# A change to a kernel

A Trainium2 kernel in raw Bass. Each change is traced through the code before it is run; then its result is given, and at the end why.

## The inputs

From the reference program:

~~~python
D_MODEL = 2048
BATCH = 1
SEQ = 256
DEPTH = 2
DEC_BATCH = 8
DEC_SEQ = 4
PAST_LEN = 2048
PAGE_SIZE = 128
N_MIXERS = 2
N_A_LAYERS = (DEPTH + 1) // 2
N_B_LAYERS = DEPTH // 2
A_HEADS = 8
A_DK = D_MODEL // (2 * A_HEADS)
A_DV = D_MODEL // A_HEADS
A_CHUNK = 64
B_EXPAND = 2
B_DINNER = B_EXPAND * D_MODEL
B_HEADDIM = 64
B_HEADS = B_DINNER // B_HEADDIM
B_GROUPS = 8
B_DSTATE = 128
B_DCONV = 4
B_CONV_DIM = B_DINNER + 2 * B_GROUPS * B_DSTATE
B_CHUNK = 128
D_FF = 5632
FFN_CONV = 3
EPS = 1e-6
kernel_name = 'hybrid_mlstm_mamba2_convffn_step'
F32 = jnp.float32
_drawn_inputs = setup_inputs
def setup_inputs(seed: int = 0) -> dict:
    key = jax.random.key(seed)
    ks = iter(jax.random.split(key, 48))
    def nrm(shape, scale):
        return scale * jax.random.normal(next(ks), shape, F32)
    a_cols = 2 * A_HEADS * A_DK + 2 * A_HEADS * A_DV + 2 * A_HEADS
    b_cols = B_DINNER + B_CONV_DIM + B_HEADS
    i_bias = nrm((N_A_LAYERS, A_HEADS), 0.1)
    f_bias = jnp.linspace(3.0, 6.0, A_HEADS, dtype=F32)[None] + nrm((N_A_LAYERS, A_HEADS), 0.1)
    dt0 = jnp.exp(jax.random.uniform(next(ks), (N_B_LAYERS, B_HEADS), F32, math.log(1e-3), math.log(1e-1)))
    b_dt_bias = dt0 + jnp.log(-jnp.expm1(-dt0))
    b_A_log = jnp.log(jax.random.uniform(next(ks), (N_B_LAYERS, B_HEADS), F32, 1.0, 16.0))
    return {
        'x_prompt': nrm((BATCH, SEQ, D_MODEL), 1.0),
        'x_sample': nrm((DEC_BATCH, DEC_SEQ, D_MODEL), 1.0),
        'state_mlstm_C': nrm((N_A_LAYERS, DEC_BATCH, A_HEADS, A_DK, A_DV), 0.3),
        'state_mlstm_n': nrm((N_A_LAYERS, DEC_BATCH, A_HEADS, A_DK), 0.3),
        'state_mlstm_m': nrm((N_A_LAYERS, DEC_BATCH, A_HEADS), 1.0),
        'state_ssm': nrm((N_B_LAYERS, DEC_BATCH, B_HEADS, B_HEADDIM, B_DSTATE), 0.5),
        'state_ssm_conv': nrm((N_B_LAYERS, DEC_BATCH, B_DCONV - 1, B_CONV_DIM), 1.0),
        'state_ffn_conv': nrm((DEPTH, DEC_BATCH, FFN_CONV - 1, 2 * D_FF), 1.0),
        'norm_mix': 1.0 + nrm((DEPTH, D_MODEL), 0.05),
        'norm_ffn': 1.0 + nrm((DEPTH, D_MODEL), 0.05),
        'norm_final': 1.0 + nrm((D_MODEL,), 0.05),
        'a_w_in': nrm((N_A_LAYERS, D_MODEL, a_cols), D_MODEL ** -0.5),
        'a_b_if': jnp.concatenate([i_bias, f_bias], axis=-1),
        'a_w_out': nrm((N_A_LAYERS, A_HEADS * A_DV, D_MODEL), (A_HEADS * A_DV) ** -0.5),
        'b_w_in': nrm((N_B_LAYERS, D_MODEL, b_cols), D_MODEL ** -0.5),
        'b_conv_w': nrm((N_B_LAYERS, B_DCONV, B_CONV_DIM), B_DCONV ** -0.5),
        'b_conv_b': nrm((N_B_LAYERS, B_CONV_DIM), 0.02),
        'b_dt_bias': b_dt_bias,
        'b_A_log': b_A_log,
        'b_D': 1.0 + nrm((N_B_LAYERS, B_HEADS), 0.1),
        'b_norm_w': 1.0 + nrm((N_B_LAYERS, B_DINNER), 0.05),
        'b_w_out': nrm((N_B_LAYERS, B_DINNER, D_MODEL), B_DINNER ** -0.5),
        'f_w_up': nrm((DEPTH, D_MODEL, 2 * D_FF), D_MODEL ** -0.5),
        'f_conv_w': nrm((DEPTH, FFN_CONV, 2 * D_FF), FFN_CONV ** -0.5),
        'f_conv_b': nrm((DEPTH, 2 * D_FF), 0.02),
        'f_w_down': nrm((DEPTH, D_FF, D_MODEL), D_FF ** -0.5),
    }
def setup_inputs(seed=0):
    import zlib
    import numpy as np
    out = dict(_drawn_inputs(seed))
    spreads = {}
    factors = {'f_conv_b': 3.875}
    for name, (base, spread) in spreads.items():
        noise = np.random.default_rng([zlib.crc32(name.encode()), seed]).standard_normal(out[name].shape)
        drawn = base * np.exp(spread * noise) if base else spread * noise
        out[name] = __import__('jax').numpy.asarray(drawn.astype(out[name].dtype))
    for name, factor in factors.items():
        out[name] = (out[name] * factor).astype(out[name].dtype)
    return out
~~~

## The kernel

This version passes the check below. Parts that the changes do not touch are left out, as marked.

~~~python
from contextlib import ExitStack
import numpy as np
import concourse.bass as bass
from concourse import mybir
F32 = mybir.dt.float32
F32R = mybir.dt.float32r
ACT = mybir.ActivationFunctionType
ALU = mybir.AluOpType
P = 128
D_MODEL = 2048
KT = D_MODEL // P
TP, NB, SL = 256, 8, 4
TS = NB * SL
T = TP + TS
A_HEADS, A_DK, A_DV = 8, 128, 256
# ... lines 16 to 59 left out
class Count:
    def __init__(self, base, *terms):
        self.base, self.terms = base, terms
    def plus(self, n):
        return Count(self.base + n, *self.terms)
    def times(self, n):
        return Count(self.base * n, *[(r, s * n) for r, s in self.terms])
# ... lines 67 to 73 left out
    def value(self):
# ... lines 75 to 78 left out
def wait(eng, sem, count):
    if isinstance(count, int):
        count = Count(count)
    if count.base <= 0:
        return
    eng.wait_ge(sem, count.value)
# ... lines 85 to 98 left out
def trunk(nc, d, o):
    with ExitStack() as ctx:
        def sb(name, shape, dt=F32, stack=ctx):
            return stack.enter_context(nc.sbuf_tensor(name, shape, dt))
# ... lines 103 to 127 left out
        with ExitStack() as st:
            ones = sb("ones", [P, P], F32, st)
            seg_drop = sb("seg_drop", [8, T], F32, st)
            a_small = sb("a_small", [8, 2 + NB], F32, st)
            a_out_hi = sb("a_out_hi", [P, KT, T], F32R, st)
            a_out_lo = sb("a_out_lo", [P, KT, T], F32R, st)
            a_io = sb("a_io", [P, 2, 6, T], F32, st)
            a_c = sb("a_c", [P, 2, NB, A_DV], F32, st)
            a_cp = sb("a_cp", [P, A_DV], F32, st)
            a_n = sb("a_n", [P, A_HEADS, NB], F32, st)
            a_nnew = sb("a_nnew", [P, A_HEADS, 1 + NB], F32, st)
            a_mnew = sb("a_mnew", [8, 1 + NB], F32, st)
            a_rows = sb("a_rows", [P, 9, T], F32, st)
            a_pick = sb("a_pick", [P, 8], F32, st)
            a_two = sb("a_two", [P, 2, T + TS], F32R, st)
            a_acol = sb("a_acol", [P, 8, 3], F32, st)
            a_wcol = sb("a_wcol", [P, 8, 3], F32, st)
            a_sel = sb("a_sel", [P, P], F32R, st)
            a_dec = sb("a_dec", [P, SC], F32, st)
# ... lines 147 to 155 stand in the diff
        with ExitStack() as st:
            act_hi = sb("act_hi", [P, FH, T], F32R, st)
            act_lo = sb("act_lo", [P, FH, T], F32R, st)
            f_old = sb("f_old", [P, 2 * FT, NB * 2], F32, st)
            f_new = sb("f_new", [P, 2 * FT, (1 + NB) * 2], F32, st)
            f_pad = sb("f_pad", [P, 4, FP], F32, st)
            f_u = sb("f_u", [P, 4, FP], F32, st)
            f_act = sb("f_act", [P, 2, T], F32, st)
        BP = 3 + TP + NB * (3 + SL)
        with ExitStack() as st:
            b_out_hi = sb("b_out_hi", [P, KT, T], F32R, st)
            b_out_lo = sb("b_out_lo", [P, KT, T], F32R, st)
            b_io = sb("b_io", [P, 2, 10, T], F32, st)
            b_sT = sb("b_sT", [P, NB, P], F32, st)
            b_s = sb("b_s", [P, NB, P], F32, st)
            b_sp = sb("b_sp", [P, P], F32, st)
            b_old = sb("b_old", [P, 6, NB * 3], F32, st)
            b_new = sb("b_new", [P, 6, (1 + NB) * 3], F32, st)
            b_pad = sb("b_pad", [P, 2, BP], F32, st)
            b_u = sb("b_u", [P, BP], F32, st)
            b_rows = sb("b_rows", [P, 3, T], F32, st)
            b_nac2 = sb("b_nac2", [P, T], F32R, st)
            b_amp = sb("b_amp", [64, 1], F32, st)
            b_fade = sb("b_fade", [P, 32, NB], F32, st)
            b_eas = sb("b_eas", [P, 64], F32, st)
            b_nac = sb("b_nac", [P, B_GROUPS, 3, 8], F32, st)
            b_dtc = sb("b_dtc", [P, B_GROUPS, 3, 8], F32, st)
            b_end = sb("b_end", [P, B_GROUPS, 3, 8], F32, st)
            b_sel = sb("b_sel", [P, 2, P], F32R, st)
# ... lines 185 to 193 stand in the diff
        a_qm = a_rows[:, 0, :].rearrange("p (b x) -> p b x", x=TS + SL)
        a_qm_of = [a_rows[:, 0, TS * b:TS * (b + 1)] for b in range(NB)]
        a_ys = a_rows[:, 1, 0:A_DV]
        a_nq = a_sum[:, P:P + TS]
        b_tmp = b_xdt[0:64, 0:2, 0:T]
        b_ea4 = b_xdt[0:64, 0, 0:P].rearrange("p (j t) -> p j t", j=4)
        b_spread = b_xdt[0:64, 1, 0:64 * NB]
        b_cm = b_rows[:, 1, :].rearrange("p (b x) -> p b x", x=TS + SL)
        b_cm_of = [b_rows[:, 1, TS * b:TS * (b + 1)] for b in range(NB)]
        b_ys = b_rows[:, 2, 0:P]
        b_th = work[:, :, :].rearrange("p a t -> p (a t)")[:, 0:BP]
        ps = ctx.enter_context(nc.psum_tensor("ps", [P, 8, 512], F32))
        M0, M1, M2, M3 = 4, 5, 6, 7
        raw_landed = [sem("raw_landed0"), sem("raw_landed1")]
        w_high, w_low, front_done, chunk_done, proj_taken, res_added = map(sem, (
            "w_high", "w_low", "front_done", "chunk_done", "proj_taken", "res_added"))
        consts_in, norm_w_in, y_weighted, y_ready, y_stored = map(sem, (
            "consts_in", "norm_w_in", "y_weighted", "y_ready", "y_stored"))
        x_in = [sem(f"x_in{n}") for n in range(4)]
# ... lines 213 to 242 left out
        gb_faded, gb_spread, b_cmr, b_yraw, b_ysr, b_gsum = map(sem, (
            "gb_faded", "gb_spread", "b_cmr", "b_yraw", "b_ysr", "b_gsum"))
        b_yst, b_decayed, b_sadd, b_spr, b_yg, b_gsq, b_gms, b_groot, b_gn, b_ghi, b_glo = map(sem, (
            "b_yst", "b_decayed", "b_sadd", "b_spr", "b_yg", "b_gsq", "b_gms", "b_groot", "b_gn", "b_ghi",
            "b_glo"))
        b_s_in, b_sT_in, b_s_out, b_sp_out, b_steps, b_xhigh, b_xlow, b_blow = map(sem, (
            "b_s_in", "b_sT_in", "b_s_out", "b_sp_out", "b_steps", "b_xhigh", "b_xlow", "b_blow"))
# ... lines 250 to 261 left out
        def _(sp):
# ... lines 263 to 299 left out
            def b_in(u, c):
                for j, t in enumerate(B_SLOTS):
                    load(c.plus(j), d["wb_in"][u.times(10).plus(t).value], CH)
            def b_out(part, c):
                with sp.Fori(0, C_PART // 2) as i:
                    for j in range(2):
                        load(c.plus(j).add(i, 2), d["wb_out"][part.times(C_PART).plus(j).add(i, 2).value], CH)
# ... lines 307 to 325 left out
        def _(pe):
# ... lines 327 to 344 left out
            def mm(out, lhs, rhs, start=True, stop=True):
                return nc.tensor.matmul(out, lhs, rhs, start=start, stop=stop, skip_group_check=True)
# ... lines 347 to 349 left out
            def norm(k):
                wait(pe, sq_added, KT * (k + 1))
                mm(ps[:, M0, 0:T], mean_mat[:], sumsq[:]).then_inc(mean_ready, 1)
            def first_project(c, bank, k):
                gemm(c, bank, hn_hi, hn_lo, range(KT), each=lambda t: wait(pe, hn_lo_ready, k * KT + t + 1))
            def score_blocks(bank, keys, queries):
                mm(ps[:, bank, 0:TP], keys[:, 0:P], queries[:, 0:TP])
                mm(ps[:, bank, TP:TP + P], keys[:, P:TP], queries[:, P:TP])
                return mm(ps[0:TS, bank, TP + P:SC], keys[:, TP:T], queries[:, TP:T])
# ... lines 359 to 370 left out
            def a_mix(u, p, j):
                q, k, v0, v1 = (a_io[:, p, n, :] for n in range(4))
                if j == 0:
# ... lines 374 to 378 left out
                    mm(ps[:, M1, 0:T + TS], a_sel[:], a_two[:, 0, :]).then_inc(a_scores, 1)
                    turn_blocks(M2, k)
                    turn_blocks(M3, v0).then_inc(a_kv0, 1)
                if j == 1:
# ... lines 383 to 385 left out
                    mm(ps[:, M3, 0:T], a_sel[:], a_two[:, 1, 0:T]).then_inc(a_v1, 1)
                if j == 2:
# ... lines 388 to 390 left out
                    for b in range(NB):
                        g = b % 4
                        m = mm(ps[TS * g:TS * (g + 1), M3, 0:A_DV], a_qm_of[b], a_c[:, p, b, :], b < 4, b >= 4)
                    m.then_inc(a_yraw, 1)
                    for e in range(2):
                        ec = slice(e * P, (e + 1) * P)
                        mm(ps[:, M0 + e, 0:TP], a_vt[:, 0, ec], a_prob[:, 0:TP], True, False)
                        mm(ps[:, M0 + e, P:TP], a_vt[:, 1, ec], a_prob[:, TP:TP + P], False, False)
                        mm(ps[:, M0 + e, TP:T], a_vt[:, 2, ec], a_prob[:, TP + P:SC], False, False)
                    wait(pe, a_summed, u.plus(1))
                    mm(ps[:, M2, 0:P], ones[:], a_prob[:, 0:P])
                    mm(ps[:, M2, P:T], ones[:], a_sum[:])
                    wait(pe, a_ysr, u.plus(1))
                    for e in range(2):
                        m = mm(ps[:, M0 + e, TP:T], a_ys[:, e * P:(e + 1) * P], fold[:], False, True)
                    m.then_inc(a_num, 1)
                if j == 3:
                    wait(pe, a_htmp, u.plus(1).times(2))
                    wait(pe, a_vmask, u.plus(1))
                    mm(ps[:, M3, 0:A_DV + 1], a_kw[:, 0, :], a_vt[:, 0, :], True, False)
                    mm(ps[:, M3, 0:A_DV + 1], a_kw[:, 1, :], a_vt[:, 1, :], False, True)
                    mm(ps[:, M3, A_DV + 1:A_DV + 1 + NB], a_kw[:, 2, :], in_batch[:])
                    for n in range(3):
                        mm(ps[:, M0 + n, :], a_k3[:], a_vm[:, 2 * n:2 * n + 2, :]).then_inc(a_cupd, 1)
                if j == 4:
                    wait(pe, a_cadd, u.times(4).plus(1))
                    mm(ps[:, M0, :], a_k3[:], a_vm[:, 6:8, :]).then_inc(a_cupd, 1)
# ... lines 418 to 484 left out
                    pe.sem_inc(pe_passed, 1)
                    down_four(h, 0, FIRST_DOWN)
                    with pe.Fori(0, KT // 4 - 1) as i:
                        down_four(h, i + 1, DOWN)
                up_four(0, 0, True)
                half(0, 1)
                half(1, 0)
            ffn(0, C_F0, N_F0, EA_F0, ED_F0, 1)
            first_project(Count(C_BGATE), (N_BIN - 1) % 4, 2)
            norm(2)
            def gate_columns_b():
                pe.wait_ge(gb_rows, 1)
                for n, row in enumerate((0, 1, 2)):
                    for b in range(3):
                        w = P if b < 2 else TS
                        m = nc.tensor.transpose(ps[0:w, M1 if n < 2 else M2, 192 * (n % 2) + 64 * b:192 * (n % 2) + 64 * b + 64],
                                                b_rows[0:64, row, b * P:b * P + w], ident[0:64, 0:64])
                pe.wait_ge(gb_faded, 1)
# ... lines 503 to 508 stand in the diff
                    wait(pe, b_silu, u.plus(1).times(6))
                    wait(pe, b_groot, u)
                    wait(pe, b_ysr, u.times(4))
                    wait(pe, b_sadd, u.times(8))
                    wait(pe, b_spr, u.times(4))
                    score_blocks(M0, bT, cT)
                    turn_blocks(M1, bT)
                    for k in range(4):
                        turn(ps[:, M2, k * P:(k + 1) * P], b_io[:, p, 2 + k, 0:P])
                        m = turn(ps[:, M3, k * P:(k + 1) * P], b_io[:, p, 2 + k, P:TP])
                    m.then_inc(b_cbx, 1)
                if j in (1, 3, 5, 7):
                    k = (j - 1) // 2
                    if j == 1:
                        wait(pe, b_xt_out, u.plus(1))
                        for n in range(4):
                            m = turn(ps[0:TS, M2, n * P:(n + 1) * P], b_io[:, p, 2 + n, TP:T])
                        m.then_inc(b_xs, 1)
                        wait(pe, b_cbx_out, u.plus(1))
                    else:
                        wait(pe, b_sadd, u.times(8).plus(2 * k))
# ... lines 530 to 542 stand in the diff
                    wait(pe, b_xs_out, u.plus(1))
                    wait(pe, b_yg, u.times(4).plus(k))
                    wait(pe, b_ysr, u.times(4).plus(k + 1))
                    halves = [(slice(64 * e, 64 * (e + 1)), slice(k * P + 64 * e, k * P + 64 * (e + 1))) for e in range(2)]
                    for e, (rows, hc) in enumerate(halves):
                        mm(ps[rows, M2, 0:TP], b_xdt[:, 0, hc], b_dec[:, e, 0:TP], True, False)
                    for e, (rows, hc) in enumerate(halves):
# ... lines 550 to 555 stand in the diff
                    wait(pe, b_spr, u.times(4).plus(k))
                    for half in range(2):
                        mm(ps[:, M0 + half, :], b_x3[:], b_bm[:, 4 * half:4 * half + 4, :])
                    mm(ps[:, M3, 0:P], b_xw[:, 0, :], b_bt[:, 0, :], True, False)
                    mm(ps[:, M3, 0:P], b_xw[:, 1, :], b_bt[:, 1, :], False, True).then_inc(b_yst, 1)
                if j == 9:
                    wait(pe, b_gsum, u.plus(1).times(2))
                    wait(pe, b_yg, u.plus(1).times(4))
                    mm(ps[:, M2, 0:T], mean_mat[:], b_io[:, p, 2, :], True, False)
                    wait(pe, b_gsq, u.plus(1).times(4))
                    mm(ps[:, M2, 0:T], mean_mat[:], b_io[:, p, 5, :], False, True).then_inc(b_gms, 1)
            def b_group(u, p, c, mixed, outs=None):
                for j in range(10):
                    if outs is not None:
                        wait(pe, proj_taken, u.times(10).plus(EA_BIN + j - 1))
                        gemm(c.plus(in_place(p, j)), 2 + j % 2, hn_hi, hn_lo, range(KT))
                        if j == 1:
                            wait(pe, proj_taken, u.times(10).plus(EA_BIN))
                        if with_out(p, j):
# ... lines 575 to 625 left out
            mm(ps[:, M0, 0:T], mean_mat[:], sumsq[:], True, False)
            wait(pe, squared, 5 * KT)
            mm(ps[:, M0, 0:T], mean_mat[:], work[:, 1, :], False, True).then_inc(mean_ready, 1)
        @block.scalar
        def _(act):
# ... lines 631 to 648 left out
            def new_tile(buf, t, added, sq, k):
                wait(act, res_added, added)
                wait(act, sq_added, sq.plus(-1))
                A(work[:, buf, :], x[:, t.value, :], ACT.Square).then_inc(squared, 1)
                if k == 4:
                    at = t.value
                    w = norm_w[:, 4, at:at + 1] if isinstance(at, int) else norm_w[:, 4, bass.ds(at, 1)]
                    A(x[:, at, :], x[:, at, :], ACT.Copy, scale=w).then_inc(y_weighted, 1)
                elif k is not None:
                    input_high(k, t.value)
# ... lines 659 to 734 left out
            def a_mix(u, p, j):
                h = u.value
                if j == 1:
# ... lines 738 to 744 left out
                    for n in range(2):
                        A(a_k3[n * TS:(n + 1) * TS, :], ps[0:TS, M2, 2 * P:3 * P], ACT.Copy, scale=a_wcol[0:TS, h, 2:3])
                    for n in (0, 2):
                        A(a_v3[n * TS:(n + 1) * TS, 0:P], ps[0:TS, M3, 2 * P:3 * P], ACT.Copy)
                    A(a_vt[:, 0:2, 0:P], ps[:, M3, 0:2 * P].rearrange("p (b e) -> p b e", b=2), ACT.Copy)
                    A(a_vt[0:TS, 2, 0:P], ps[0:TS, M3, 2 * P:3 * P], ACT.Copy).then_inc(a_kv0_tok, 1)
                    wait(act, a_dlog, u.plus(1))
                    A(a_dec[:], a_dec[:], ACT.Exp, scale=-1.0).then_inc(a_dexp, 1)
                if j == 2:
# ... lines 754 to 757 left out
                    for n in (0, 2):
                        A(a_v3[n * TS:(n + 1) * TS, P:2 * P], ps[0:TS, M2, 2 * P:3 * P], ACT.Copy)
                    A(a_em[:], ps[:, M3, 0:T], ACT.Exp, scale=-1.0).then_inc(a_v1_tok, 1)
                if j == 3:
                    for e in range(2):
                        wait(act, a_htmp, u.times(2).plus(e + 1))
                        A(a_out_hi[:, u.times(2).plus(e).value, :], a_h[:, e, :], ACT.Copy).then_inc(a_hhi, 1)
                if j == 4:
                    wait(act, a_cupd, u.times(4).plus(1))
                    wait(act, a_cp_out, u.times(16))
                    A(a_nnew[:, h, 0:1], ps[:, M3, A_DV:A_DV + 1], ACT.Copy)
                    A(a_cp[:], ps[:, M3, 0:A_DV], ACT.Copy).then_inc(a_cp_ready, 1)
# ... lines 770 to 791 left out
            def ffn(layer, c0, ea0, ed0, k):
                first = 2 * FT * layer
                def half(h):
                    last = layer == 1 and h == 1
                    def pair(i, par, first_pair=False):
                        m = Count(first // 2 + par).add(h, FH).add(i, 2)
                        for j in range(2):
# ... lines 799 to 811 left out
                            w = lambda tap: f_conv[:, layer, n.value, tap:tap + 1]
# ... lines 813 to 815 left out
                        A(act_hi[:, Count(par).add(i, 2).value, :], f_act[:, par, :], ACT.Copy).then_inc(f_ahi, 1)
# ... lines 817 to 829 left out
            def gates_b(j):
# ... lines 831 to 839 left out
                if j == 6:
# ... lines 841 to 843 left out
                    A(b_ea4, b_rows[0:64, 0, TP:T].unsqueeze(1).to_broadcast([64, 4, TS]), ACT.Exp,
                      scale=-1.0).then_inc(gb_faded, 1)
            def gate_columns_b():
# ... lines 847 to 854 left out
                for e in range(2):
                    rows = slice(64 * e, 64 * (e + 1))
                    m = A(b_fade[rows, :, :], ps[rows, M3, :].rearrange("p (m e b) -> p e m b", e=2, b=NB)[:, e, :, :],
# ... lines 858 to 860 left out
            def b_first_tap(u, p, slot):
# ... lines 862 to 864 left out
                if j < 6:
                    wait(act, b_silu, n)
                    w = lambda tap: b_conv[:, n.value, tap:tap + 1]
# ... lines 868 to 878 left out
            def samples_high(n):
                wait(act, b_xwr, n.plus(1))
                A(b_x3[0:TS, :], b_xw[0:TS, 2, :], ACT.Copy)
                A(b_x3[TS:2 * TS, :], b_xw[0:TS, 2, :], ACT.Copy).then_inc(b_xhigh, 1)
            def b_mix(u, p, j):
                if j == 1:
# ... lines 885 to 891 left out
                    for n in (0, 2):
                        A(b_b3[n * TS:(n + 1) * TS, :], ps[0:TS, M1, 2 * P:3 * P], ACT.Copy)
                    A(b_bt[0:TS, 2, :], ps[0:TS, M1, 2 * P:3 * P], ACT.Copy).then_inc(b_cbx_out, 1)
                if j in (2, 4, 6, 8):
                    k = (j - 2) // 2
                    n = u.times(4).plus(k)
                    wait(act, b_yraw, n.plus(1))
                    wait(act, b_yst, n.times(2))
                    for e in range(2):
                        head = n.times(2).plus(e).value
                        col = slice(head, head + 1) if isinstance(head, int) else bass.ds(head, 1)
                        m = A(b_ys[:, 64 * e:64 * (e + 1)], ps[:, M3, P + 64 * e:P + 64 * (e + 1)], ACT.Copy, scale=b_eas[:, col])
# ... lines 904 to 908 left out
                if j in (3, 5, 7, 9):
# ... lines 910 to 913 left out
                    A(b_sp[:], ps[:, M3, 0:P], ACT.Copy).then_inc(b_spr, 1)
# ... lines 915 to 963 left out
        def _(dve):
            own = Own(dve, dve_own)
            V = nc.vector
            STT, TT, TS_ = V.scalar_tensor_tensor, V.tensor_tensor, V.tensor_scalar
# ... lines 968 to 979 left out
            def norm(k, between=None):
# ... lines 981 to 983 left out
                V.reciprocal(rstd[:], rstd[:]).then_inc(rstd_ready, 1)
                wait(dve, rstd_ready, k + 1)
            def input_low(k, t):
                wait(dve, hn_hi_ready, t.plus(KT * k + 1))
                t = t.value
                w = norm_w[:, k, t:t + 1] if isinstance(t, int) else norm_w[:, k, bass.ds(t, 1)]
                STT(hn_lo[:, t, :], x[:, t, :], w, hn_hi[:, t, :].bitcast(F32), ALU.mult, ALU.subtract).then_inc(hn_lo_ready, 1)
            def down(c0, n0, last=False, k=None):
                def four(i, tail, order=DOWN):
                    for n, (j, q) in enumerate(order):
                        ahead = tail and j == 3
                        if q == 1:
                            wait(dve, chunk_done, c0.plus(n + 1).add(i, 8))
                            t = Count(j).add(i, 4).value
# ... lines 998 to 1006 left out
            def out_chunk(c, n0, m, t, k=None, then=None):
                front(c.plus(2))
                wait(dve, chunk_done, c.plus(1))
                for e in range(2):
                    xt = x[:, t.plus(e).value, :]
# ... lines 1012 to 1024 left out
                cols = slice(n * PART, (n + 1) * PART)
                TT(w_lo[:, c, cols], w_raw[:, c, cols], w_hi[:, c, cols].bitcast(F32),
                   ALU.subtract).then_inc(w_low if n % 2 else part_low, 1)
            for n in range(4):
                split_part(0, n)
                if n == 0:
                    dve.wait_ge(norm_w_in, 16)
                for t in range(4 * n, 4 * n + 4):
                    input_low(0, Count(t))
            for n in range(4):
                split_part(1, n)
            split(Count(2))
            dve.wait_ge(consts_in, N_CONSTS)
            own.link(TT(fold[:], ident[:, 0:TS], ident[:, TS:2 * TS], ALU.add))
            own.link(TT(fold[:], fold[:], ident[:, 2 * TS:3 * TS], ALU.add))
            TT(fold[:], fold[:], ident[:, 3 * TS:P], ALU.add)
            TT(a_pick[:], ident[:, 0:8], ident[:, TS:TS + 8], ALU.add).then_inc(picks_ready, 1)
            V.memset(in_batch[3 * TS:P, :], 0.0)
            V.memset(a_vt[:, 2, 0:A_DV], 0.0)
# ... lines 1044 to 1049 stand in the diff
            m0 = a_small[:, 2:2 + NB]
            def gates(j):
                if j == 0:
                    dve.wait_ge(ga_exp, 1)
                    TS_(row(2), row(3), 1.0, None, ALU.add).then_inc(ga_onep, 1)
                    dve.wait_ge(ga_onep, 1)
                    own.link(TS_(row(5), row(2), -1.0, None, ALU.add))
                    own.link(TT(row(5), row(3), row(5), ALU.subtract))
                    own.link(V.reciprocal(row(6), row(2)))
                    own.link(TT(row(5), row(5), row(6), ALU.mult))
                if j == 1:
                    dve.wait_ge(ga_ln, 1)
                    own.link(TT(row(4), row(4), row(5), ALU.add))
                    own.link(STT(row(1), row(1), 0.0, row(4), ALU.min, ALU.subtract))
                    own.link(V.tensor_tensor_scan(row(3), seg_keep[0:8, :], row(1), 0.0, ALU.mult, ALU.add))
                    own.link(TT(row(4), row(0), row(3), ALU.subtract))
                if j == 5:
                    dve.wait_ge(ga_high, 2)
                    high = a_two[0:8].bitcast(F32)
# ... lines 1069 to 1071 left out
                if j == 2:
                    own.link(V.tensor_copy(row(2), row(4)))
                    own.mark(TS_(a_rows[0:8, 2, 0:1], a_rows[0:8, 4, 0:1], 0.0, None, ALU.max))
                    own.link(TT(packed(row(2))[:, :, 0], packed(row(4))[:, :, 0], m0, ALU.max))
                    own.link(V.tensor_tensor_scan(row(5), seg_drop[:], row(2), 0.0, ALU.add, ALU.max))
                    own.link(TT(row(7), row(3), row(5), ALU.add))
                    TS_(a_rows[0:8, 6, 0:TP], a_rows[0:8, 4, 0:TP], a_rows[0:8, 5, TP - 1:TP], None, ALU.subtract)
                    m_end = packed(row(5))[:, :, SL - 1:SL].to_broadcast([8, NB, SL])
                    TT(packed(row(6)), packed(row(4)), m_end, ALU.subtract)
                    TT(packed(row(8)), m0.unsqueeze(2).to_broadcast([8, NB, SL]), packed(row(5)), ALU.subtract)
                    V.tensor_copy(a_mnew[:, 0:1], a_rows[0:8, 7, TP - 1:TP])
                    V.tensor_copy(a_mnew[:, 1:], packed(row(7))[:, :, SL - 1]).then_inc(ga_logs, 1)
# ... lines 1084 to 1087 left out
            def a_mix(u, p, j):
                h = u.value
                q = a_io[:, p, 0, TP:T]
                if j == 1:
# ... lines 1092 to 1097 left out
                    a_link(u, 1, V.tensor_copy(a_wi[:], ps[:, M1, T:T + TS]))
                    by_batch = lambda t: t.rearrange("p (b l) -> p b l", l=SL)
                    a_link(u, 2, TT(a_qm[:, :, 0:SL], by_batch(q), by_batch(a_wi[:]), ALU.mult))
                    TT(by_batch(a_nq), a_qm[:, :, 0:SL], a_n[:, h, :].unsqueeze(2).to_broadcast([P, NB, SL]), ALU.mult)
# ... lines 1102 to 1107 left out
                if j == 2:
                    wait(dve, a_v1_tok, u.plus(1))
                    TT(a_k3[2 * TS:3 * TS, :], a_kw[0:TS, 2, :], a_k3[0:TS, :].bitcast(F32), ALU.subtract)
                    TT(a_v3[TS:2 * TS, :], a_vt[0:TS, 2, 0:A_DV], a_v3[0:TS, :].bitcast(F32), ALU.subtract).then_inc(a_klow, 1)
                    wait(dve, a_otanh, u.times(2).plus(2))
                    a_link(u, 3, TS_(a_io[:, p, 4:6, :], a_io[:, p, 4:6, :], 0.5, 0.5, ALU.mult, ALU.add))
                if j == 3:
# ... lines 1115 to 1118 left out
                    a_link(u, 6, V.reciprocal(a_em[:], a_em[:]))
                    a_link(u, 7, TT(a_io[:, p, 4:6, :], a_io[:, p, 4:6, :], a_em[:].unsqueeze(1).to_broadcast([P, 2, T]), ALU.mult))
                    for e in range(2):
                        TT(a_h[:, e, :], ps[:, M0 + e, 0:T], a_io[:, p, 4 + e, :], ALU.mult).then_inc(a_htmp, 1)
                    for e in range(2):
                        n = u.times(2).plus(e)
                        wait(dve, a_hhi, n.plus(1))
                        TT(a_out_lo[:, n.value, :], a_h[:, e, :], a_out_hi[:, n.value, :].bitcast(F32),
                           ALU.subtract).then_inc(a_hlo, 1)
                last_step = a_wi[:].rearrange("p (b l) -> p b l", l=SL)[:, :, SL - 1]
                def c_add(n):
                    wait(dve, a_cupd, u.times(4).plus(n + 1))
                    for e in range(2):
                        b = 2 * n + e
                        m = STT(a_c[:, p, b, :], a_c[:, p, b, :], a_wi[:, SL * b + SL - 1:SL * (b + 1)],
                                ps[:, M0 + n % 3, e * A_DV:(e + 1) * A_DV], ALU.mult, ALU.add)
                    m.then_inc(a_cadd, 1)
                if j == 4:
# ... lines 1137 to 1139 left out
                    TT(a_nnew[:, h, 1:1 + NB], a_nnew[:, h, 1:1 + NB], ps[:, M3, A_DV + 1:A_DV + 1 + NB], ALU.add)
# ... lines 1141 to 1144 left out
            def a_evict(u):
                wait(dve, a_yraw, u.plus(1))
                V.tensor_copy(a_ys, ps[:, M3, 0:A_DV]).then_inc(a_ysr, 1)
# ... lines 1148 to 1180 left out
            own.link(V.memset(a_rows[:, 0, :], 0.0))
# ... lines 1182 to 1190 left out
            def ffn(layer, c0, n0, ea0, k):
# ... lines 1192 to 1197 left out
                else:
                    dve.wait_ge(b_s_out, 16 * 32)
                    dve.wait_ge(b_sp_out, 16 * 32)
                    dve.wait_ge(b_new_out, 16 * B_GROUPS)
                for s in range(4):
                    V.memset(f_pad[:, s, 0:2], 0.0).then_inc(f_conved, 1)
                def half(h):
                    last = layer == 1 and h == 1
                    def pair(i, par, first_pair=False):
                        m = Count(first // 2 + par).add(h, FH).add(i, 2)
                        for j in range(2):
# ... lines 1209 to 1230 left out
                            w = lambda tap: f_conv[:, layer, n.value, tap:tap + 1]
# ... lines 1232 to 1235 left out
                                ALU.add).then_inc(f_conved, 1)
                        wait(dve, f_silu, m.plus(1))
                        wait(dve, f_conved, m.times(2).plus(2 + 4 * (layer + 1)))
                        TT(prod[:, 0:TP], prod[:, 0:TP], v[:, 0:TP], ALU.mult)
                        TT(packed(prod), packed(prod), f_samples(v)[:, :, 0:SL], ALU.mult).then_inc(f_prod, 1)
                        wait(dve, f_ahi, m.plus(1))
                        t = Count(par).add(i, 2).value
                        TT(act_lo[:, t, :], f_act[:, par, :], act_hi[:, t, :].bitcast(F32), ALU.subtract).then_inc(f_alo, 1)
                    if h == 0:
                        pair(0, 0, True)
                        pair(0, 1)
                    with dve.Fori(0, FH // 2 - (h == 0)) as i:
                        for par in range(2):
                            pair(i + 1 if h == 0 else i, par)
                    down(Count(c0 + 2 * FH).add(h, C_FHALF), n0 + 2 * FH, last, 2 if layer == 0 and h == 1 else None)
                half(0)
                half(1)
            ffn(0, C_F0, N_F0, EA_F0, 1)
            dve.wait_ge(f_new_out, 16)
# ... lines 1255 to 1260 stand in the diff
            split(Count(C_BGATE + 2))
            norm(2)
            TT(b_rows[0:64, 1, :], ps[0:64, (N_BIN - 1) % 4, 0:T], rstd[0:64, :], ALU.mult).then_inc(proj_taken, 1)
            brow = lambda n: b_rows[0:64, n, :] if n < 3 else b_tmp[:, n - 3, :]
            def gates_b(j):
                if j == 3:
                    dve.wait_ge(gb_exp, 1)
                    TS_(brow(3), brow(2), 1.0, None, ALU.add).then_inc(gb_onep, 1)
                    dve.wait_ge(gb_onep, 1)
                    own.link(TS_(brow(0), brow(3), -1.0, None, ALU.add))
                    own.link(TT(brow(0), brow(2), brow(0), ALU.subtract))
                    own.link(V.reciprocal(brow(2), brow(3)))
                    own.link(TT(brow(0), brow(0), brow(2), ALU.mult))
                if j == 4:
                    dve.wait_ge(gb_ln, 1)
                    own.link(TT(brow(4), brow(4), brow(0), ALU.add))
                    own.link(STT(brow(1), brow(1), 0.0, brow(4), ALU.max, ALU.add))
                    own.link(TS_(brow(4), brow(1), b_amp[:], None, ALU.mult))
                    own.link(V.tensor_tensor_scan(brow(0), seg_keep[:], brow(4), 0.0, ALU.mult, ALU.add))
                if j == 7:
# ... lines 1281 to 1283 left out
                    TT(b_spread.rearrange("p (h b) -> p h b", b=NB), head_ident[0:64, :].unsqueeze(2).to_broadcast([64, 64, NB]),
                       b_ea4[:, 0, SL - 1:TS:SL].unsqueeze(1).to_broadcast([64, 64, NB]), ALU.mult).then_inc(gb_spread, 1)
                if j == 5:
                    own.link(TS_(b_rows[0:64, 2, 0:TP], b_rows[0:64, 0, 0:TP], -1.0, b_rows[0:64, 0, TP - 1:TP], ALU.mult, ALU.add))
                    end = packed(brow(0))[:, :, SL - 1:SL].to_broadcast([64, NB, SL])
# ... lines 1289 to 1299 left out
            def b_post(u, p, slot):
                j = B_SLOTS[slot]
                n = u.times(6).plus(j)
                if j < 6:
                    wait(dve, proj_taken, u.times(10).plus(EA_BIN + slot + 1))
                    pad, out = b_pad[:, j % 2, :], b_u[:, 0:BP - 3]
                    w = lambda tap: b_conv[:, n.value, tap:tap + 1]
# ... lines 1307 to 1329 left out
            def b_mix(u, p, j):
                uv = u.value
                if j == 1:
# ... lines 1333 to 1335 left out
                    V.tensor_copy(b_cm[:, :, 0:SL], packed(b_io[:, p, 1, :])).then_inc(b_cmr, 1)
                    TT(heads(b_xdt[:, 0, :]), heads(ps[:, M2, :]), b_dtc[:, uv, 0, :].unsqueeze(2).to_broadcast([P, 8, 64]), ALU.mult)
                    TT(heads(b_xdt[:, 1, :]), heads(ps[:, M3, :]), b_dtc[:, uv, 1, :].unsqueeze(2).to_broadcast([P, 8, 64]),
                       ALU.mult).then_inc(b_xt_out, 1)
                    wait(dve, b_cbx_out, u.plus(1))
                    TT(b_b3[TS:2 * TS, :], b_bt[0:TS, 2, :], b_b3[0:TS, :].bitcast(F32), ALU.subtract).then_inc(b_blow, 1)
                if j == 2:
                    wait(dve, b_xs, u.plus(1))
                    TT(heads(b_xdt[0:TS, 2, :]), heads(ps[0:TS, M2, :]),
                       b_dtc[0:TS, uv, 2, :].unsqueeze(2).to_broadcast([TS, 8, 64]), ALU.mult).then_inc(b_xs_out, 1)
# ... lines 1346 to 1357 left out
            def samples_low(n):
                wait(dve, b_xhigh, n.plus(1))
                TT(b_x3[2 * TS:3 * TS, :], b_xw[0:TS, 2, :], b_x3[0:TS, :].bitcast(F32), ALU.subtract).then_inc(b_xlow, 1)
            def b_weights(u, j):
                if j in (2, 4, 6, 8):
# ... lines 1363 to 1365 left out
                    TT(b_dec[:], b_dec[:], b_cb[:].unsqueeze(1).to_broadcast([P, 2, SC]), ALU.mult).then_inc(b_wts, 1)
                    if j == 2:
                        samples_low(n)
            def b_outputs(u, p, j):
                if j in (3, 5, 7, 9):
# ... lines 1371 to 1374 left out
                    b_link(u, k + 1, STT(y, b_io[:, p, 2 + k, :], b_skip[:, n.value, 0:1], ps[:, M2, 0:T], ALU.mult, ALU.add))
# ... lines 1376 to 1379 left out
                    for half in range(2):
                        s = b_s[:, 4 * half:4 * half + 4, :]
# ... lines 1382 to 1384 left out
            def b_norm_root(u):
                wait(dve, b_groot, u.plus(1))
                b_link(u, 5, V.reciprocal(b_r[:], b_r[:]))
            def b_norm_scale(u, p, tiles=range(4)):
                for k in tiles:
                    tile = b_io[:, p, 6 + k, :]
                    STT(tile, tile, b_normw[:, u.times(4).plus(k).value, 0:1], b_r[:], ALU.mult, ALU.mult).then_inc(b_gn, 1)
# ... lines 1392 to 1397 left out
            def b_group(u, p, c, mixed, outs=None):
# ... lines 1399 to 1427 left out
                if mixed is None:
                    dve.wait_ge(gb_done, 1)
                    own.link(V.memset(b_rows[:, 1, :], 0.0))
# ... lines 1431 to 1457 left out
            for first, last in Y_PARTS:
                t = slice(first, last)
                wait(dve, y_weighted, last)
                TT(x[:, t, :], x[:, t, :], rstd[:].unsqueeze(1).to_broadcast([P, last - first, T]),
                   ALU.mult).then_inc(y_ready, 1)
        @block.gpsimd
        def _(pool):
            G = nc.gpsimd
            own = Own(pool, pool_own)
            G.memset(eps[:], EPS).then_inc(eps_ready, 1)
            def until(sem, count):
                wait(pool, sem, count)
                if isinstance(count, Count) and count.terms:
                    pool.sem_inc(pool_passed, 1)
            def add_square(r, square):
                until(squared, r.plus(1))
                until(sq_added, r)
                G.tensor_tensor(sumsq[:], sumsq[:], square, ALU.add).then_inc(sq_added, 1)
            def residual(norms, sq0, used=None, layer=None, tiles=KT):
                until(mean_ready, norms)
                if used is not None:
                    until(*used)
# ... lines 1480 to 1482 left out
                own.link(G.memset(sumsq[:], 0.0))
# ... lines 1484 to 1488 left out
            def mixed_out(layer):
                if layer == 0:
# ... lines 1491 to 1494 left out
                    until(a_hlo, Count(2 * A_HEADS))
                else:
                    pool.wait_ge(b_s_out, 16 * 32)
                    pool.wait_ge(b_sp_out, 16 * 32)
                    pool.wait_ge(b_new_out, 16 * B_GROUPS)
            own.link(G.memset(sumsq[:], 0.0))
            for t in range(KT):
                if t < POOL_SQUARES:
                    pool.wait_ge(x_in[t // 4], 16)
                    wait(pool, sq_added, t)
                    G.tensor_tensor(rstd[:], x[:, t, :], x[:, t, :], ALU.mult).then_inc(squared, 1)
                add_square(Count(t), rstd[:] if t < POOL_SQUARES else work[:, t % 2, :])
            pool.dma_start(a_c[:, 0, :, :], d["a_c"][0]).then_inc(a_c_in[0], 16)
            pool.wait_ge(consts_in, N_CONSTS)
            pool.wait_ge(picks_ready, 1)
            def a_mix(u, p, j):
                if j == 0:
                    until(a_v1, u)
                    G.tensor_copy(a_sel[:], a_pick[:, bass.ds(u.value, 1)].to_broadcast([P, P])).then_inc(a_sel_ready, 1)
                if j == 1 and not (u.base == A_HEADS - 1 and not u.terms):
                    nxt = u.plus(1)
                    until(a_c_out[1 - p], nxt.half().times(16))
                    pool.dma_start(a_c[:, 1 - p, :, :], d["a_c"][nxt.value]).then_inc(a_c_in[1 - p], 16)
                if j == 2:
# ... lines 1519 to 1525 stand in the diff
                    pool.dma_start(o["C_s"][u.value], a_c[:, p, :, :]).then_inc(a_c_out[p], 16)
                    until(a_cp_ready, u.plus(1))
                    pool.dma_start(o["C_p"][u.value], a_cp[:]).then_inc(a_cp_out, 16)
            def head(u, p):
                for j in range(6):
                    a_mix(u, p, j)
            head(Count(0), 0)
            with pool.Fori(0, 3) as i:
                for n in range(2):
                    head(Count(1 + n, (i, 2)), 1 - n)
            head(Count(7), 1)
            pool.dma_start(o["n"], a_nnew[:]).then_inc(a_nm_out, 16)
            pool.dma_start(o["m"], a_mnew[:]).then_inc(a_nm_out, 16)
            residual(1, Count(KT), (a_htmp, Count(2 * A_HEADS)), 0)
            def ffn(layer, k):
                first = 2 * FT * layer
                pool.wait_ge(f_old_in, 16 * (layer + 1))
                def half(h):
                    with pool.Fori(0, FH // 2) as i:
                        for s in range(4):
                            n = Count(s).add(h, 2 * FH).add(i, 4)
                            until(f_conved, n.plus(first + 1 + 4 * layer))
                            pad = f_samples(f_pad[:, s, :])
                            G.tensor_copy(pad[:, :, 0:2], f_old[:, n.value, :].rearrange("p (b k) -> p b k", k=2)).then_inc(f_prefix, 1)
                            until(f_tap0, n.plus(first + 1))
                            G.tensor_copy(f_new[:, n.value, 0:2], f_pad[:, s, TP:TP + 2])
                            G.tensor_copy(f_new[:, n.value, 2:].rearrange("p (b k) -> p b k", k=2),
# ... lines 1553 to 1560 left out
            until(mean_ready, 3)
            def load_state(n):
                pool.dma_start(b_sT[:], d["b_sT"][n.value]).then_inc(b_sT_in, 16)
            def b_fill(u, j):
                n = u.times(6).plus(j)
                if j == 0:
                    until(b_old_in, u.plus(1).times(16))
                until(b_conved, n.plus(1))
                G.tensor_copy(b_samples(b_pad[:, j % 2, :])[:, :, 0:3],
                              b_old[:, j, :].rearrange("p (b k) -> p b k", k=3)).then_inc(b_prefix, 1)
            def b_post(u, p, j):
# ... lines 1572 to 1575 left out
                if j == 0:
                    until(b_new_out, u.times(16))
                until(b_tap0, n.plus(1))
                G.tensor_copy(b_new[:, j, 0:3], b_pad[:, j % 2, TP:TP + 3])
                G.tensor_copy(b_new[:, j, 3:].rearrange("p (b k) -> p b k", k=3), pad[:, :, SL:SL + 3]).then_inc(b_kept, 1)
                if j == 5:
                    until(b_prefix, n.plus(1))
                    if u.base < B_GROUPS - 1:
                        pool.dma_start(b_old[:], d["b_old"][u.plus(1).value]).then_inc(b_old_in, 16)
                    until(b_kept, n.plus(1))
                    pool.dma_start(o["bconv"][u.value], b_new[:]).then_inc(b_new_out, 16)
            def b_first(u, j):
                if j in (1, 2, 4, 6):
                    k = j // 2
                    n, uv, ch = u.times(4).plus(k), u.value, slice(k * P, (k + 1) * P)
                    until(b_xs_out, u.plus(1))
                    until(b_yst, n.times(2))
                    for b in range(3):
                        w = P if b < 2 else TS
                        m = G.tensor_tensor(b_xw[0:w, b, :].rearrange("p (h e) -> p h e", e=64),
                                            b_xdt[0:w, b, ch].rearrange("p (h e) -> p h e", e=64),
                                            b_end[0:w, uv, b, 2 * k:2 * k + 2].unsqueeze(2).to_broadcast([w, 2, 64]), ALU.mult)
                    m.then_inc(b_xwr, 1)
# ... lines 1599 to 1609 stand in the diff
                    until(b_rowsr, n)
                    G.tensor_copy(b_sel[:], head_ident[:, bass.ds(u.times(8).plus(2 * k).value, 2)].unsqueeze(2)
                                  .to_broadcast([P, 2, P])).then_inc(b_selr, 1)
                if j == 0:
                    select(0)
# ... lines 1615 to 1621 stand in the diff
                    n = u.times(4).plus(k)
                    if k < 3:
                        select(k + 1)
                    until(b_s_in, n.plus(1).times(16))
                    dec = b_fade[:, n.value, :].unsqueeze(2).to_broadcast([P, NB, P])
                    G.tensor_tensor(b_s[:], b_s[:], dec, ALU.mult).then_inc(b_decayed, 1)
                if j in (3, 5, 7, 9):
                    k = (j - 3) // 2
                    n = u.times(4).plus(k)
                    until(b_sadd, n.plus(1).times(2))
                    pool.dma_start(o["ssm_s"][n.value], b_s[:]).then_inc(b_s_out, 16)
                    if k in (1, 2):
                        until(b_gsq, n.plus(1))
                        until(b_gsum, u.times(2).plus(k - 1))
                        G.tensor_tensor(b_io[:, p, 2, :], b_io[:, p, 2, :], b_io[:, p, 2 + k, :], ALU.add).then_inc(b_gsum, 1)
                    until(b_spr, n.plus(1))
                    pool.dma_start(o["ssm_p"][n.value], b_sp[:]).then_inc(b_sp_out, 16)
            def b_group(u, p, mixed):
                if mixed is not None:
# ... lines 1641 to 1668 left out
def kernel(**inputs):
# ... lines 1670 to 1717 left out
    ins = {
# ... lines 1719 to 1737 left out
        "b_sT": ssm.transpose(1, 3, 0, 2),
        "b_s": ssm.transpose(1, 2, 0, 3),
# ... lines 1740 to 1750 left out
    outs = {"y": (P, KT, T), "C_s": (A_HEADS, P, NB, A_DV), "C_p": (A_HEADS, P, A_DV), "n": (P, A_HEADS, 1 + NB),
# ... lines 1752 to 1773 left out
~~~

## The check

Each version is built for the chip and then run in the instruction-level simulator with its race detector on. The run must end, and the outputs must be finite and agree with the reference within bounds. A version can fail by a data race, a semaphore race, a deadlock, NaN or inf, wrong values, a read of memory that it has not written, or a refusal by the build. The simulator fills memory that was never written with NaN and refuses most reads of bytes that still belong to an earlier tile. The race detector takes semaphore waits and drains, with what follows from them, as order. Queue order serves between TensorE's matmuls and transposes, except in the row-tile case below; on another engine it does not order a compute instruction's write after an earlier compute instruction's read, whatever the distance. It also counts as data races, when nothing orders them, two engines on one PSUM bank and 32-partition quadrant, reads included; two matmuls from different row tiles of one tiling mode into one bank and quadrant; and two Pool instructions in which different Q7 cores both read or both write the same 16 partitions, the cores being counted from each operand's start partition. A wait on an engine's compute instruction covers its earlier compute instructions. Most reads of SBUF or PSUM bytes last written under another tensor's name are refused, padding included.

## Change 1, to the kernel above

~~~diff
--- before.py
+++ after.py
@@ -147,9 +147,9 @@
             a_prob = sb("a_prob", [P, SC], F32, st)
             a_kw = sb("a_kw", [P, 3, P], F32, st)
             a_vt = sb("a_vt", [P, 3, A_DV + 1], F32, st)
-            a_k3 = sb("a_k3", [3 * TS, P], F32R, st)
+            a_k3 = sb("a_k3", [P, P], F32R, st)
             a_v3 = sb("a_v3", [3 * TS, A_DV], F32R, st)
-            a_vm = sb("a_vm", [3 * TS, NB, A_DV], F32R, st)
+            a_vm = sb("a_vm", [P, NB, A_DV], F32R, st)
             a_wi = sb("a_wi", [P, TS], F32, st)
             a_sum = sb("a_sum", [P, P + TS], F32, st)
         FP = 2 + TP + NB * (2 + SL)
@@ -185,9 +185,9 @@
             b_cb = sb("b_cb", [P, SC], F32, st)
             b_dec = sb("b_dec", [P, 2, SC], F32, st)
             b_bt = sb("b_bt", [P, 3, P], F32, st)
-            b_x3 = sb("b_x3", [3 * TS, P], F32R, st)
+            b_x3 = sb("b_x3", [P, P], F32R, st)
             b_b3 = sb("b_b3", [3 * TS, P], F32R, st)
-            b_bm = sb("b_bm", [3 * TS, NB, P], F32R, st)
+            b_bm = sb("b_bm", [P, NB, P], F32R, st)
             b_xdt = sb("b_xdt", [P, 3, 4 * P], F32, st)
             b_xw = sb("b_xw", [P, 3, P], F32, st)
         a_h, a_em, b_r = work, sumsq, sumsq
@@ -503,6 +503,13 @@
                 nc.tensor.transpose(ps[:, M2, 192:256], b_xdt[0:64, 0, 0:P], ident[0:64, 0:64])
                 pe.wait_ge(gb_spread, 1)
                 mm(ps[:, M3, :], mean_mat[0:64, :], b_spread).then_inc(gb_turned, 1)
+            def b_carried(u, k):
+                wait(pe, b_spr, u.times(4).plus(max(k - 1, 0)))
+                wait(pe, b_sT_in, u.times(4).plus(k + 1).times(16))
+                for b in range(NB):
+                    g = b % 4
+                    m = mm(ps[TS * g:TS * (g + 1), M3, P:2 * P], b_cm_of[b], b_sT[:, b, :], b < 4, b >= 4)
+                m.then_inc(b_yraw, 1)
             def b_mix(u, p, j):
                 bT, cT = b_io[:, p, 0, :], b_io[:, p, 1, :]
                 if j == 0:
@@ -530,13 +537,9 @@
                     wait(pe, b_selr, u.times(4).plus(k + 1))
                     mm(ps[:, M0, 0:T], b_sel[:, 0, :], b_nac2[:])
                     mm(ps[:, M1, 0:T], b_sel[:, 1, :], b_nac2[:]).then_inc(b_rowsr, 1)
-                    wait(pe, b_cmr, u.plus(1))
-                    wait(pe, b_spr, u.times(4).plus(k))
-                    wait(pe, b_sT_in, u.times(4).plus(k + 1).times(16))
-                    for b in range(NB):
-                        g = b % 4
-                        m = mm(ps[TS * g:TS * (g + 1), M3, P:2 * P], b_cm_of[b], b_sT[:, b, :], b < 4, b >= 4)
-                    m.then_inc(b_yraw, 1)
+                    if j == 1:
+                        wait(pe, b_cmr, u.plus(1))
+                        b_carried(u, 0)
                 if j in (2, 4, 6, 8):
                     k = (j - 2) // 2
                     wait(pe, b_wts, u.times(4).plus(k + 1))
@@ -550,6 +553,8 @@
                         mm(ps[rows, M2, P:TP], b_xdt[:, 1, hc], b_dec[:, e, TP:TP + P], False, False)
                     for e, (rows, hc) in enumerate(halves):
                         mm(ps[rows, M2, TP:T], b_xdt[:, 2, hc], b_dec[:, e, TP + P:SC], False, False)
+                    if k < 3:
+                        b_carried(u, k + 1)
                     mm(ps[:, M2, TP:T], b_ys, fold[:], False, True).then_inc(b_yst, 1)
                     wait(pe, b_xlow, u.times(4).plus(k + 1))
                     wait(pe, b_bmask, u.plus(1))
@@ -1044,6 +1049,8 @@
             V.memset(a_vt[:, :, A_DV:A_DV + 1], 1.0)
             V.memset(a_dec[:], 0.0)
             V.memset(a_prob[:, TP + P:SC], 0.0)
+            V.memset(a_k3[3 * TS:P, :].bitcast(F32), 0.0)
+            V.memset(a_vm[3 * TS:P, :, :].bitcast(F32), 0.0)
             V.memset(a_kw[:, 2, :], 0.0).then_inc(a_padded, 1)
             V.memset(a_two[:].bitcast(F32), 0.0).then_inc(ga_high, 1)
             row = lambda n: a_rows[0:8, n, :]
@@ -1255,6 +1262,8 @@
             wait(dve, mean_ready, 3)
             for s in range(2):
                 V.memset(b_pad[:, s, 0:3], 0.0).then_inc(b_conved, 1)
+            V.memset(b_x3[3 * TS:P, :].bitcast(F32), 0.0)
+            V.memset(b_bm[3 * TS:P, :, :].bitcast(F32), 0.0)
             V.memset(b_cb[:], 0.0)
             V.memset(b_dec[:], 0.0)
             V.memset(b_xdt[:, 2, :], 0.0)
@@ -1519,7 +1528,7 @@
                     until(a_v1_tok, u.plus(1))
                     until(a_cupd, u.times(4))
                     until(a_klow, u.plus(1))
-                    G.tensor_tensor(a_vm[:], a_v3[:].bitcast(F32).unsqueeze(1).to_broadcast([3 * TS, NB, A_DV]),
+                    G.tensor_tensor(a_vm[0:3 * TS], a_v3[:].bitcast(F32).unsqueeze(1).to_broadcast([3 * TS, NB, A_DV]),
                                     in_batch[0:3 * TS, :].unsqueeze(2).to_broadcast([3 * TS, NB, A_DV]), ALU.mult).then_inc(a_vmask, 1)
                 if j == 5:
                     until(a_cadd, u.plus(1).times(4))
@@ -1599,11 +1608,11 @@
                 if j in (1, 3, 5, 7):
                     k = (j - 1) // 2
                     n = u.times(4).plus(k)
-                    until(b_s_out, n.times(16))
-                    pool.dma_start(b_s[:], d["b_s"][n.value]).then_inc(b_s_in, 16)
                     if not (u.base == B_GROUPS - 1 and k == 3):
                         until(b_yraw, n.plus(1))
                         load_state(n.plus(1))
+                    until(b_s_out, n.times(16))
+                    pool.dma_start(b_s[:], d["b_s"][n.value]).then_inc(b_s_in, 16)
             def b_mix(u, p, j):
                 def select(k):
                     n = u.times(4).plus(k)
@@ -1615,7 +1624,7 @@
                 if j == 1:
                     until(b_cbx_out, u.plus(1))
                     until(b_blow, u.plus(1))
-                    G.tensor_tensor(b_bm[:], b_b3[:].bitcast(F32).unsqueeze(1).to_broadcast([3 * TS, NB, P]),
+                    G.tensor_tensor(b_bm[0:3 * TS], b_b3[:].bitcast(F32).unsqueeze(1).to_broadcast([3 * TS, NB, P]),
                                     in_batch[0:3 * TS, :].unsqueeze(2).to_broadcast([3 * TS, NB, P]), ALU.mult).then_inc(b_bmask, 1)
                 if j in (2, 4, 6, 8):
                     k = (j - 2) // 2
~~~

### Trace

1. Hunks in order.
 - `a_k3`, `a_vm`, `b_x3` and `b_bm` grow from 96 to 128 partitions. Their bytes per partition stay the same.
 - PE gains `b_carried(u, k)`, with waits on `b_spr` and `b_sT_in`, eight matmuls into `ps[..., M3, P:2P]`, and a `b_yraw` increment.
 - The old block in PE j = 1, 3, 5, 7 becomes `b_carried(u, 0)` at j = 1 only. `b_carried(u, k + 1)` enters j = 2, 4, 6 before the fold matmul.
 - DVE gains four memsets of rows 96 to 127.
 - Two Pool products write `[0:3 * TS]`.
 - Pool issues `load_state` before the `b_s` load.

2. Space. Fewer partitions still reserve the same bytes on all 128, so `[96, ...]` to `[128, ...]` moves no address. No space sum is needed.

3. Operands of the taller matmuls. `mm(ps[:, M0 + n, :], a_k3[:], a_vm[:, 2 * n:2 * n + 2, :])` now has K = 128, M = 128 and N = 2*256 = 512, which is one bank. `b_x3[:]` with `b_bm[:, 4 * half:4 * half + 4, :]` gives N = 4*128 = 512. Both sides start at partition 0 and have 128 rows, so they match. The memsets start at partition 96, a quadrant start, and cover 32 rows. They write through `.bitcast(F32)`, the form that `V.memset(a_two[:].bitcast(F32), 0.0)` already has for an F32R tensor. Zero is exact in either format.

4. Are rows 96 to 127 written in full before the first read, under the right name?
 - `a_k3[3 * TS:P, :]` covers all 128 columns and `a_vm[3 * TS:P, :, :]` all 8*256. The b pair does likewise.
 - Later writers stay below row 96: ACT writes `a_k3[n * TS:(n + 1) * TS]` for n = 0, 1, DVE writes `[2 * TS:3 * TS]`, and Pool writes `a_vm[0:3 * TS]`. In b, `b_x3` gets rows 0:32, 32:64 and 64:96.
 - The pad adds 0*0, so sums are unchanged and no NaN enters.

5. Does PE see those zeros? In phase a, PE waits for `a_vmask`. Pool raised it after `until(a_klow, ...)`, and DVE raised `a_klow` after its memsets. A wait on an engine's compute instruction covers its earlier compute instructions, so the chain holds. In phase b, PE waits for `b_xlow` from DVE and for `b_bmask`, whose Pool producer waited for `b_blow` from DVE. Both come after the memsets.

6. Can the b memsets land on bytes still in use by the FFN, whose stack the b stack overlays? They stand after `dve.wait_ge(f_new_out, 16)` and `wait(dve, mean_ready, 3)`. The third mean matmul follows the FFN down matmuls on PE and the residual squares, so reads of `act_hi` and `act_lo` are over. The f_new store has landed. DVE itself waited for `f_ahi` before its `act_lo` write. The a memsets are in the opening phase, before any f or b tensor is in use.

7. `b_yraw` counts. Each group has one increment at j = 1 and one each at j = 2, 4, 6, so four, as before. For u = 0 the values are 1, 2, 3, 4. At j = 8, k = 3 and `if k < 3` skips. No call reaches a fifth state, and the last group asks for none beyond its own.

8. M3 columns P:2P. Could `b_carried(u, k + 1)` overwrite state k's product before ACT takes it? PE passed `wait(pe, b_ysr, u.times(4).plus(k + 1))` at the top of the same step, and `b_ysr` marks that ACT has copied it. For u = 0, k = 0 it waits for 1, then writes product 1. At k = 2 it waits for 3, then writes product 3.

9. M3 columns 0:P, same bank and quadrants. ACT reads them for `b_sp` and raises `b_spr`. Before carried k', the last state matmul there is k'-2, whose eviction makes `b_spr` 4u + k'-1. The wait is `u.times(4).plus(max(k - 1, 0))`: k' = 1 gives 4u, k' = 2 gives 4u + 1, k' = 3 gives 4u + 2. These are exact. For k' = 0 the wait is 4u, covering the previous group's last eviction.

10. Flags. The state matmul k follows carried k+1 with start True on M3 0:P, clearing bits for the whole bank. Is a group open there? Carried runs `b < 4, b >= 4`, so it is finished before. PE queue order keeps data intact, and first_mm clears bits, not data. The open group in M2 TP:T is in another bank and still gets its fold. Within carried, K is 128, so the four outputs are column tiles in four different quadrants, not row tiles.

11. ACT's read of product k+1 now stands near PE's state matmul k in the same bank. ACT waits `b_yraw` n+1 and `b_yst` 2n. For n = 1 that is 2, reached only when state matmul 0 has completed. PE's next M3 write is carried 2, behind `b_ysr` 2 and `b_spr` 1. No overlap opens.

12. `b_ys`. The fold of k reads it after carried k+1. ACT rewrites it only after `b_yst` 2(n+1), which the fold's increment feeds. Covered.

13. `b_sT`, one buffer. PE needs `b_sT_in` 16*(4u + k' + 1). Pool at j = 1 waits for `b_yraw` 4u + 1 and loads state 1, and PE at j = 2 consumes it. At j = 3 it waits for 4u + 2 (PE j = 2) and loads state 2 for PE j = 4. At j = 7 of group 0 it waits for 4, met at PE j = 6, and loads state 4 for group 1. One load is in flight at a time, so increments cannot mix.

14. Deadlock by the earlier demand? PE j = 2 also needs `b_xlow` (Pool's `b_xw` at j = 1) and `b_bmask`. Pool's `until(b_yst, n.times(2))` for k = 1 is at j = 2, after the state 1 load. For k = 2 it is at j = 4, after the load at j = 3. Pool's j = 3 store waits for `b_sadd` 2 and `b_spr` 1, both fed by PE j = 2. At j = 5 Pool waits for `b_gsq` 2, which comes from head pair 1 of PE j = 4, and PE j = 6 is what wants the load after it. No cycle forms. The order of `b_first` and `b_mix` in Pool's `b_group` is left out, but `until(b_s_out, n.times(16))` in `b_first` j = 3 already needs the store from `b_mix` j = 3 to be issued first.

15. Moving the `b_s` load later: its guard `b_s_out` n*16 is unchanged, and Pool's `until(b_s_in, ...)` at j = 2 follows it. The added wait for `b_yraw` is met by PE j = 1, which does not need `b_s`.

16. `b_cm` is written once per group before `b_cmr`. Its last read moves earlier, from j = 7 to j = 6, and the j = 1 wait covers later calls of the group. Does any waiter lean on `b_yraw` to cover the `b_sel` matmuls? Printed waiters are ACT for M3 and Pool for `b_sT`. `b_sel` is guarded by `until(b_rowsr, n)`. DVE's waits before rewriting `b_cm` are left out, and a count of 4u there would still cover the four reads.

17. Weighing: every printed new access closes. The riskiest is carried k+1 into M3 ahead of state matmul k, closed by `wait(pe, b_ysr, u.times(4).plus(k + 1))` together with the `b_spr` wait of step 9. Remaining doubt lies in left-out waits. The forecast is a pass.

Verdict before the run: it passes the check (chance of passing: 87 in 100).

### Result

The version passed the check. It also gave the right result on a Trainium2 chip.

## Why change 1 passed

A near version deadlocked:

~~~text
DeadlockException: Deadlock detected!
simulate(): machine quiescent with 16 timeline(s) still parked — deadlock:
  core 0 I-15305: parked on SemWait { wait: SyncWait { sync_type: semaphore, id: 230, ant_name: Some("b_yst"), wait_mode: sem_ge_imm, wait_value: Some(2), wait_reg: None }, receive_overhead_ns: 8 }
  core 0 I-19481: parked on SemWait { wait: SyncWait { sync_type: semaphore, id: 230, ant_name: Some("b_yst"), wait_mode: sem_ge_imm, wait_value: Some(1), wait_reg: None }, receive_overhead_ns: 7 }
[cut]
~~~

From that version to this one:

~~~diff
--- before.py
+++ after.py
@@ -505,5 +505,5 @@
                 mm(ps[:, M3, :], mean_mat[0:64, :], b_spread).then_inc(gb_turned, 1)
             def b_carried(u, k):
-                wait(pe, b_spr, u.times(4).plus(k))
+                wait(pe, b_spr, u.times(4).plus(max(k - 1, 0)))
                 wait(pe, b_sT_in, u.times(4).plus(k + 1).times(16))
                 for b in range(NB):
~~~

The easiest place to break is PE's j = 2. `b_carried(u, 1)` now stands before the fold matmul and the state matmul, and each of those raises `b_yst` by one. ACT raises `b_spr` with `A(b_sp[:], ps[:, M3, 0:P], ACT.Copy)`, a copy of that state matmul's result.

The near version waited `u.times(4).plus(k)`. For u = 0 and k = 1, PE needs `b_spr` 1, whose source matmul is still behind that wait on the same queue. `b_yst` therefore stays at 0. The message fits: timelines are parked on `b_yst` at 1 and at 2. It names no engine. The waiter for 2 is likely ACT or Pool, whose printed waits ask for `n.times(2)`. PE's own parked `b_spr` wait is likely in the cut part.

The passing line, `u.times(4).plus(max(k - 1, 0))`, asks 4u, 4u, 4u + 1, 4u + 2 for k = 0 to 3. Each value counts only evictions of state matmuls already issued, so PE can go on. It is also enough: for k = 1 to 3 the last state matmul in M3 before carried k is k - 2, and its copy makes `b_spr` 4u + k - 1; for k = 0 it is the previous group's last one, whose copy makes 4u. ACT's read thus ends before PE writes the bank. The code decides the cycle.

The trace in hindsight. The forecast was right. Step 9 decided it: its values 4u, 4u + 1 and 4u + 2 recount correctly. It tested only whether the wait is large enough. Step 14 asked about deadlock but traced `b_xlow`, `b_bmask`, `b_sadd` and `b_gsq`, not `b_spr` against a state matmul behind the wait, which is where the near version stopped.

Step 15 is incomplete: "met by PE j = 1" holds for k = 0 only; for k = 1 and 2 the increments come from PE j = 2 and 4, and for k = 3 from j = 6.

Steps 8 (`b_ysr` as ACT's mark), 14 (Pool's group order) and 16 (rewriting `b_cm`) rested on left-out lines; the pass settles those doubts for the check, and the right chip result agrees. The other counts recompute correctly.

To carry over. When a matmul block moves ahead of another on the PE queue, recount the semaphore wait that guards the bank from both sides: high enough to cover the last access to the bank that no earlier wait covers, and no higher than evictions of matmuls already issued ahead of the wait.
